# A change to a kernel

A Trainium2 kernel in raw Bass. Each change is traced through the code before it is run; then its result is given, and at the end why.

## The inputs

From the reference program:

~~~python
D_MODEL = 1024
BATCH = 1
SEQ = 1024
DEPTH = 1
DEC_BATCH = 1
DEC_SEQ = 32
PAST_LEN = 128
CHUNK = 64
Q_BLOCK = 128
RMS_EPS = 1e-6
NEG_INF = -1e30
MLA_HEADS = 8
QK_NOPE = 64
QK_ROPE = 32
QK_DIM = QK_NOPE + QK_ROPE
V_DIM = 64
Q_LORA = 256
KV_LORA = 128
ROPE_BASE = 10000.0
ATTN_SCALE = QK_DIM ** -0.5
RWKV_HEADS = 8
RWKV_HEAD = 64
RWKV_DIM = RWKV_HEADS * RWKV_HEAD
W_LORA = 64
A_LORA = 64
G_LORA = 128
LN_X_EPS = 64e-5
N_BRANCH = 2
BRANCH_DIM = 512
MLA_COLS = Q_LORA + KV_LORA + QK_ROPE
RWKV_COLS = 3 * RWKV_DIM + W_LORA + A_LORA + G_LORA
GATE_COLS = N_BRANCH * D_MODEL
IN_COLS = MLA_COLS + RWKV_COLS + GATE_COLS
N_GROUPS = 4
EXPERTS_PER_GROUP = 8
N_EXPERTS = N_GROUPS * EXPERTS_PER_GROUP
EXPERT_FF = 256
TOP_K = 2
MOE_BLOCK = 128
kernel_name = "hybrid_mla_rwkv7_hiermoe_stream_step"
~~~

The reference program's inputs, by name, type and shape:

~~~text
x_prompt: float32 [1, 1024, 1024]
x_sample: float32 [1, 32, 1024]
cache_kv_latent: float32 [1, 1, 128, 128]
cache_k_rope: float32 [1, 1, 128, 32]
state_wkv: float32 [1, 1, 8, 64, 64]
state_shift: float32 [1, 1, 1, 1792]
norm_mix_g: float32 [1, 1024]
w_in: float32 [1, 1024, 4256]
q_norm_g: float32 [1, 256]
w_uq: float32 [1, 256, 8, 96]
kv_norm_g: float32 [1, 128]
w_ukv: float32 [1, 128, 8, 128]
q_head_norm_g: float32 [1, 96]
k_head_norm_g: float32 [1, 96]
rwkv_mu: float32 [1, 1792]
rwkv_w0: float32 [1, 512]
rwkv_w2: float32 [1, 64, 512]
rwkv_a0: float32 [1, 512]
rwkv_a2: float32 [1, 64, 512]
rwkv_g2: float32 [1, 128, 512]
rwkv_k_k: float32 [1, 512]
rwkv_k_a: float32 [1, 512]
rwkv_r_k: float32 [1, 8, 64]
rwkv_lnx_g: float32 [1, 512]
rwkv_lnx_b: float32 [1, 512]
w_out: float32 [1, 2, 512, 1024]
norm_ffn_g: float32 [1, 1024]
w_router_group: float32 [1, 1024, 4]
b_router_group: float32 [1, 4]
w_router_expert: float32 [1, 1024, 4, 8]
b_router_expert: float32 [1, 4, 8]
w_expert_gate: float32 [1, 32, 1024, 256]
w_expert_up: float32 [1, 32, 1024, 256]
w_expert_down: float32 [1, 32, 256, 1024]
~~~

## The kernel

This version passes the check below. Parts that the changes do not touch are left out, as marked.

~~~python
import math
from contextlib import ExitStack
import concourse.bass as bass
from concourse import mybir
F32 = mybir.dt.float32
I32 = mybir.dt.int32
U32 = mybir.dt.uint32
ALU = mybir.AluOpType
ACT = mybir.ActivationFunctionType
AX = mybir.AxisListType.X
P = 128
D = 1024
DC = D // P
SEQ, DEC, PAST = 1024, 32, 128
NPT = SEQ // P
NT = NPT + 1
PAST_TILE = NT
EPS = 1e-6
H, NOPE, ROPE, VD = 8, 64, 32, 64
# ... lines 20 to 22 left out
MLA = QL + KL + ROPE
NEG = -1e30
HB = H // 2
RD, RH = 512, 64
ZC = 1792
ZT = ZC // P
W_LORA = 64
PAIRS = RD // P
# ... lines 31 to 41 left out
START = 1
class InOrder:
    def __init__(self, eng, sem):
        self.eng, self.sem, self.n = eng, sem, 0
# ... lines 46 to 52 left out
def at(x, t):
    s = x[bass.ds(t, 1)]
    names = "bcdef"[:len(s.shape) - 2]
    return s.rearrange("o a " + " ".join(names) + " -> (o a) " + " ".join(names))
# ... lines 57 to 78 left out
def inputs_stage(nc, io, early):
    HK = H * QK // 2
    with ExitStack() as c:
        sb = lambda n, s: c.enter_context(nc.sbuf_tensor("a_" + n, s, F32))
        sems = []
        def sem(n):
            sems.append(c.enter_context(nc.semaphore("a_" + n)))
            return sems[-1]
        banks = [c.enter_context(nc.psum_tensor(f"a_ps{i}", [P, 512], F32)) for i in range(8)]
# ... lines 88 to 102 left out
        hT = [sb(f"hT{j}", [P, DC, P]) for j in range(2)]
# ... lines 104 to 129 left out
        x_in, xT_in, h_stored = ([sem(f"{n}{j}") for j in range(2)] for n in ("x_in", "xT_in", "h_stored"))
        wz_in = [sem(f"wz_in{n}") for n in range(4)]
# ... lines 132 to 141 left out
        def _(sp):
# ... lines 143 to 150 left out
            def store_h(t):
                sp.wait_ge(h_ready, t + 1)
                sp.dma_start(io["hT_d"][t], hT[t % 2][:]).then_inc(h_stored[t % 2], 16)
# ... lines 154 to 168 left out
            def load_for_mixing():
# ... lines 170 to 172 left out
                for dst, src in mixing_consts(early, io):
                    sp.dma_start(dst, src).then_inc(early["consts_in"], 16)
                sp.dma_start(early["zm"][0], io["zm_d"][0]).then_inc(early["zm_in0"], 16)
                sp.dma_start(early["hT"][0][:], io["hT_d"][0]).then_inc(early["hT_in0"], 16)
                sp.dma_start(early["wg"][0][:], io["w_gates"][:, :, 0:512]).then_inc(early["wg_in0"], 16)
# ... lines 178 to 184 left out
            for dst, src in ((wq[:], io["w_uq"]), (trigs[:], io["trig"].rearrange("t p n -> p t n")),
# ... lines 186 to 190 left out
                sp.dma_start(dst, src).then_inc(consts_in, 16)
# ... lines 192 to 230 left out
        def _(dve):
# ... lines 232 to 250 left out
            def shifted(t):
# ... lines 252 to 264 left out
                if t == NT - 1:
                    dve.tensor_copy(zlast[:, 1, :], zt[:, :, DEC]).then_inc(row_kept, 1)
# ... lines 267 to 319 left out
            dve.wait_ge(consts_in, 16 * 8)
# ... lines 321 to 336 left out
        def _(act):
# ... lines 338 to 343 left out
            def copy_p1(t):
                act.wait_ge(p1_done, t + 1)
                act.wait_ge(c_ready, turn(t))
                act.activation(p1[:], banks[P1_BANK][:, 0:MLA], ACT.Copy).then_inc(p1_copied, 1)
# ... lines 348 to 354 left out
            def copy_z(t, n):
# ... lines 356 to 359 left out
                act.activation(z[t % 2][:, g:g + k, 1:], banks[Z_BANKS[n % 2]][:, 0:k * P].rearrange("p (a b) -> p a b", a=k),
                               ACT.Copy).then_inc(z_copied, 1)
            def copy_cT(t):
                act.wait_ge(cT_done, turn(t) + 1)
                a = 2 if t == PAST_T else 0
                act.activation(cT[:, a:, :], banks[C_BANK][:, a * P:3 * P].rearrange("p (a b) -> p a b", b=P),
                               ACT.Copy).then_inc(cT_copied, 1)
# ... lines 367 to 383 left out
            def copy_turned(t):
# ... lines 385 to 387 left out
                for n, (b, h) in enumerate(turned_banks(t)):
                    act.wait_ge(qkT_done, turns_before(t) + n + 1)
                    act.activation(qkT[:, first + h:first + h + 4, :], banks[b][0:QK, :], ACT.Copy).then_inc(qkT_copied, 1)
# ... lines 391 to 490 left out
                turn_heads(t)
def mixing(nc, io, early):
# ... lines 493 to 499 stand in the diff
    there = lambda t: 0 <= t < NT
    with ExitStack() as c:
        sb = lambda n, s: c.enter_context(nc.sbuf_tensor("b_" + n, s, F32))
        sems = []
        def sem(n):
            sems.append(c.enter_context(nc.semaphore("b_" + n)))
            return sems[-1]
# ... lines 507 to 520 stand in the diff
        la = sb("la", [P, P])
        sg = sb("sg", [P, P])
        kk = sb("kk", [P, PAIRS, P])
        kn = sb("kn", [P, PAIRS, P])
# ... lines 525 to 536 left out
        rkk = kn
        tok = [sb(f"tok{j}", [P, 3, RD]) for j in range(2)]
        bon = [sb(f"bon{j}", [P, H]) for j in range(2)]
# ... lines 540 to 555 left out
        (set_done, lora_in, kk_sq, lora_done, gate_done, gate_copied, w_sum, w_sig, a_sum, a_sig, nn_ready, nn_root,
         cs_ready, e_ready, inverse_ready, feats_ready, v_turned, v_copied, rows_done, rows_copied, bon_done, bon_copied, wc_ready,
         gram_done, gram_copied, T_ready, U_ready, low_done, low_copied, merge_done, merged, x_done, x_copied, w_done, w_copied,
         y_done, y_copied, d_done, s_ready, var_ready, var_root, out_ready, ob_stored, state_out, state_stored,
         logits_done, logits_copied, bonus_ready, lower_copied, U_begun, no_logits, dve_step) = (sem(n) for n in (
             "set_done lora_in kk_sq lora_done gate_done gate_copied w_sum w_sig a_sum a_sig nn_ready nn_root "
             "cs_ready e_ready inverse_ready feats_ready v_turned v_copied rows_done rows_copied bon_done bon_copied wc_ready "
             "gram_done gram_copied T_ready U_ready low_done low_copied merge_done merged x_done x_copied w_done w_copied "
# ... lines 564 to 570 stand in the diff
        CONSTS = 11
        def after(eng, sem, n):
# ... lines 573 to 579 stand in the diff
        parts_upto = lambda q: (q // NT * NT - q // NT + q % NT) * DC + q // NT * 2
        fill_upto = lambda s: sum(fill_of(i, k) for i in range(-1, s + 1) for k in range(2 * NL))
        stores_upto = lambda q: 16 * sum(1 if tile_of(i) < LAST else len(QUADS) for i in range(q % 2, q, 2))
        def fill_of(s, k):
            return 3 if s < 0 else FILL_OF[k]
        @block.sync
        def _(sp):
            def load_hT(q):
# ... lines 588 to 596 stand in the diff
                sp.dma_start(zms[n % 2][:], io["zm_d"][n]).then_inc(zm_in[n % 2], 16)
            def store_logits(q):
                sp.wait_ge(logits_copied, q + 1)
                if tile_of(q) < LAST:
                    sp.dma_start(io["gate_d"][tile_of(q), :, unit_of(q), :], logits[q % 2][:]).then_inc(logits_stored[q % 2], 16)
                    return
                for n, rows in enumerate(QUADS):
                    sp.dma_start(io["gate_d"][LAST, 0:DEC, unit_of(q), n * FOLDED:(n + 1) * FOLDED],
                                 logits[q % 2][rows, 0:FOLDED]).then_inc(logits_stored[q % 2], 16)
            for n in range(2):
                sp.dma_start(io["gate_d"][LAST, DEC:, 2 * n:2 * n + 2, :], io["x"][LAST, DEC:, :].rearrange("p (a b) -> p a b", a=2)).then_inc(no_logits, 16)
# ... lines 608 to 613 stand in the diff
                    sp.wait_ge(out_ready, s - 1)
                    sp.dma_start(io["ob_d"][s - 2], y[:]).then_inc(ob_stored, 16)
                for _ in range(6):
                    if q < ITEMS and parts_upto(q + 1) <= fill_upto(s):
# ... lines 618 to 625 stand in the diff
                if s == LAST:
                    sp.wait_ge(bon_done, NT)
                    sp.wait_ge(v_turned, NT)
                    load_head(sp, io, early, 0, 0, early["head_in0"])
# ... lines 630 to 632 left out
            sp.dma_start(io["ob_d"][LAST], y[:]).then_inc(ob_stored, 16)
            sp.wait_ge(state_out, 2)
            sp.dma_start(io["wkv"][1], grown[:]).then_inc(state_stored, 16)
            sp.wait_ge(state_stored, 32)
            sp.wait_ge(ob_stored, 16 * NT)
            for j in range(2):
                sp.wait_ge(logits_stored[j], stores_upto(ITEMS + j))
            sp.wait_ge(no_logits, 32)
        @block.gpsimd
        def _(pool):
            pool.memset(bias[:, 0:1], CENTRE)
            pool.memset(bias[:, 1:2], -CENTRE)
            pool.memset(one[:], 1.0)
# ... lines 646 to 648 left out
        def _(dve):
            step = InOrder(dve, dve_step)
            dve.wait_ge(consts_in, 16 * CONSTS)
            dve.wait_ge(set_done, 1)
            step(dve.tensor_tensor(ident64[:], ident[:, 0:HALF_T], ident[:, HALF_T:], ALU.add))
            col = lambda a, n: spread(a.unsqueeze(2), [P, n, P])
            r_of, k_of = lambda n: zms[n % 2][:, 0:PAIRS], lambda n: zms[n % 2][:, PAIRS:2 * PAIRS]
            heads = lambda a: spread(a.unsqueeze(2), [P, H, RH])
            def keys_squared(n):
                dve.wait_ge(zm_in[n % 2], 16 * (n // 2 + 1))
                after(dve, bon_done, n)
                step(dve.tensor_tensor(kk[:], k_of(n), col(k_k, PAIRS), ALU.mult))
                dve.tensor_tensor(kn[:], kk[:], kk[:], ALU.mult).then_inc(kk_sq, 1)
            def sums(n):
# ... lines 663 to 669 stand in the diff
                for p in range(PAIRS):
                    ins = dve.tensor_tensor_scan(cs[:, p, :], one[:], sig[:, p, :], 0.0, ALU.mult, ALU.add)
                step(ins)
# ... lines 673 to 685 left out
            def scaled_ar(n):
# ... lines 687 to 691 left out
                dve.tensor_tensor(rkk[:], rkk[:], col(r_k, PAIRS), ALU.mult).then_inc(feats_ready, 1)
# ... lines 693 to 735 left out
            def variance(t):
# ... lines 737 to 739 left out
                dve.tensor_scalar(st[:, 1], st[:, 1], 1.0 / RH, GN_EPS, ALU.mult, ALU.add).then_inc(var_ready, 1)
            def bonuses(t):
                dve.wait_ge(v_copied, t + 1)
                dve.wait_ge(bon_copied, t + 1)
# ... lines 744 to 819 left out
        def _(act):
            act.wait_ge(set_done, 1)
            def lora(n):
                act.wait_ge(zm_in[n % 2], 16 * (n // 2 + 1))
# ... lines 824 to 832 left out
            def key_root(n):
                act.wait_ge(nn_ready, n + 1)
                act.activation(kn[:], kn[:], ACT.Sqrt).then_inc(nn_root, 1)
            def decay(n):
# ... lines 837 to 841 left out
                rows = P if n < LAST else DEC
                act.activation(wc[n % 3][:], cs[:, :, rows - 1], ACT.Exp, scale=-KAPPA).then_inc(wc_ready, 1)
            def gate(n):
                act.wait_ge(gate_done, n + 1)
                after(act, out_ready, n - 2)
                act.activation(gs[n % 3][:], banks[C0][:], ACT.Copy).then_inc(gate_copied, 1)
            def values(n):
# ... lines 849 to 851 left out
                act.activation(tok[n % 2][:, 2, :], banks[XD][:], ACT.Copy).then_inc(v_copied, 1)
            def rows(n):
                act.wait_ge(rows_done, n + 1)
                after(act, d_done, n - 1)
                act.activation(tok[n % 2][:, 0, :], banks[C0][:], ACT.Copy)
                act.activation(tok[n % 2][:, 1, :], banks[C1][:], ACT.Copy).then_inc(rows_copied, 1)
# ... lines 858 to 864 stand in the diff
            def copy_w(t):
                act.wait_ge(w_done, t + 1)
                act.activation(W[:], banks[WY][:], ACT.Copy).then_inc(w_copied, 1)
            def copy_lower(t):
# ... lines 869 to 872 left out
                act.activation(U_right[HALF_T:, h:, :], U[t % 2][HALF_T:, 0:h, :], ACT.Copy).then_inc(lower_copied, 1)
            def copy_y(t):
                act.wait_ge(y_done, t + 1)
                after(act, ob_stored, 16 * t)
                act.activation(y[:], banks[WY][:].rearrange("p (h d) -> p h d", h=H), ACT.Copy).then_inc(y_copied, 1)
# ... lines 878 to 881 left out
            def copy_logits():
                q = done[0]
# ... lines 884 to 890 stand in the diff
                    copy_logits()
            issued = 0
# ... lines 893 to 925 left out
        def _(pe):
            pe.wait_ge(consts_in, 16 * CONSTS)
            pe.wait_ge(set_done, 1)
            filled = [0, 0]
            def fill(count):
                for _ in range(count):
                    q, part = filled
                    if q == ITEMS:
                        return
                    u = unit_of(q)
# ... lines 936 to 949 stand in the diff
                        mm.then_inc(logits_done, 1)
            def lora(n):
                pe.wait_ge(lora_in, n + 1)
                after(pe, gram_copied, PAIRS * n)
                for p in range(PAIRS):
                    cols = slice(p * P, (p + 1) * P)
                    pe.matmul(banks[C0][:, cols], wa2[0:W_LORA, cols], la[0:W_LORA, :], start=True, stop=True)
# ... lines 957 to 970 stand in the diff
            def rows(n):
                pe.wait_ge(inverse_ready, n + 1)
                pe.wait_ge(gate_copied, n + 1)
                pe.wait_ge(a_sum, n + 1)
                for p in range(PAIRS):
                    cols = slice(p * P, (p + 1) * P)
                    pe.transpose(banks[C0][:, cols], kt[:, p, :], ident[:])
                    mm = pe.transpose(banks[C1][:, cols], bt[:, p, :], ident[:])
# ... lines 979 to 987 stand in the diff
                    pe.wait_ge(feats_ready, n + 1)
                    pe.wait_ge(rows_copied, n + 1)
                else:
                    pe.wait_ge(gram_copied, PAIRS * n + p)
                for j in range(2):
                    bank = banks[(C0, C1)[j]]
                    f = slice(RH * j, RH * j + RH)
                    pe.matmul(bank[:, 0:2 * P], bt[f, p, :], art[n % 2][f, p, :], start=True, stop=True)
                    mm = pe.matmul(bank[:, 2 * P:], kt[f, p, :], art[n % 2][f, p, :], start=True, stop=True)
                mm.then_inc(gram_done, 1)
# ... lines 998 to 1003 stand in the diff
                    for h in (2 * p, 2 * p + 1):
                        cols = slice(h * RH, (h + 1) * RH)
                        for q in HALVES:
                            mm = pe.matmul(banks[XD][q, cols], M[t % 2][:, h, 1, 0:P][:, q], tok[t % 2][:, 2, cols],
                                           start=False, stop=(h % 2 == 1))
                mm.then_inc(x_done, 1)
            def solved(t):
                pe.wait_ge(x_copied, t + 1)
# ... lines 1012 to 1017 left out
                if t < LAST:
                    pe.wait_ge(lower_copied, t + 1)
                    for h in range(H):
                        cols = slice(h * RH, (h + 1) * RH)
                        mm = pe.matmul(banks[WY][HALF_T:, cols], U_right[:, h, :], X[:, cols], start=True, stop=True)
                mm.then_inc(w_done, 1)
            def state(t):
# ... lines 1025 to 1030 stand in the diff
                        pe.matmul(banks[XD][q, cols], tok[t % 2][0:real, 1, cols], W[0:real, cols], start=True, stop=False)
                    for q, cols in heads:
                        mm = pe.matmul(banks[XD][q, cols], tok[t % 2][0:real, 0, cols], tok[t % 2][0:real, 2, cols],
# ... lines 1034 to 1113 left out
def load_head(sp, io, early, h, j, sem):
    head = lambda x: x[:, :, bass.ds(h, 1), :]
    sp.dma_start(early["qT"][j], head(io["qT_d"][0:NT]).rearrange("t d o n -> d t (o n)")).then_inc(sem, 16)
    sp.dma_start(early["kT"][j], head(io["kT_d"]).rearrange("t d o n -> d t (o n)")).then_inc(sem, 16)
    sp.dma_start(early["v"][j], head(io["v_d"]).rearrange("t p o n -> p t (o n)")).then_inc(sem, 16)
def attention(nc, io, keep, early):
    STEPS = NT
    with ExitStack() as c:
        sb = lambda n, s: c.enter_context(nc.sbuf_tensor("c_" + n, s, F32))
        sems = []
        def sem(n):
            sems.append(c.enter_context(nc.semaphore("c_" + n)))
            return sems[-1]
        ps = lambda n, s: c.enter_context(nc.psum_tensor("c_" + n, s, F32))
# ... lines 1128 to 1133 stand in the diff
        probs = [sb(f"probs{i}", [P, NPT * P]) for i in range(2)]
        probsT = sb("probsT", [P, NPT, P])
        top = sb("top", [P, 2])
# ... lines 1137 to 1139 left out
        (const_in, score_done, score_free, top_ready, exp_done, turn_done, turn_dve, turn_act, probs_free, pv_done, acc_copied,
         total_free, dve_step) = (sem(n) for n in (
             "const_in score_done score_free top_ready exp_done turn_done turn_dve turn_act probs_free pv_done acc_copied "
             "total_free dve_step").split())
# ... lines 1144 to 1149 stand in the diff
        keys = [[(k, P) for k in range(i + 1)] for i in range(NPT)] + [[(PAST_TILE, P), (NPT, DEC)]]
        width = [sum(n for _, n in ks) for ks in keys]
        ROUND = 2 * STEPS
        ROUNDS = H // 2
        head_of = lambda p: p // STEPS % 2
        TILE_ORDER = (NPT - 1, 0, NPT - 2, 1, NPT - 3, 2, NPT - 4, NPT, 3)
        tile_of = lambda p: TILE_ORDER[p % STEPS]
# ... lines 1157 to 1163 left out
        def _(sp):
            def load(u, j):
                load_head(sp, io, early, u * 2 + j, j, head_in[j])
            def body(u, ahead):
                for j in range(2):
                    part = bass.ds(u * 2 + j, 1)
                    sp.dma_start(keep["wo"][:, part, :], io["w_out"][:, part, :]).then_inc(keep["branch_weights_in"], 16)
                    sp.wait_ge(acc_copied, ROUND * u + STEPS * (j + 1) + START)
                    sp.dma_start(io["oa_d"][:, :, bass.ds(u * 2 + j, 1), :].rearrange("t p o n -> p t (o n)"),
# ... lines 1173 to 1180 stand in the diff
                             (begun["places"][:], io["places"].partition_broadcast(P)), (begun["nobody"][:], io["nobody"])):
                sp.dma_start(dst, src).then_inc(keep["begun_in"]["consts"], 16)
            sp.dma_start(begun["gate0"][:], io["gate_d"][0]).then_inc(keep["begun_in"]["gate"], 16)
# ... lines 1184 to 1191 stand in the diff
            def maximum(u, p):
                b, s = p % 2, tile_of(p)
                sc = score[b][:].rearrange("p a n -> p (a n)")
                dve.wait_ge(score_done, ROUND * u + p + 1 + START)
                if s < NPT:
                    step(dve.memset(sc[0:64, width[s] - 64:width[s]], NEG))
                dve.tensor_reduce(top[:, b:b + 1], sc[:, 0:width[s]], AX, ALU.max, negate=True).then_inc(top_ready, 1)
            def body(u, ahead):
                step.lap()
                for p in range(ROUND):
# ... lines 1202 to 1208 left out
                    else:
                        step(dve.tensor_copy(probsT[:, 0, :], turned[0][:, 0:P]))
                        dve.tensor_copy(probsT[0:DEC, 1, :], turned[0][0:DEC, P:2 * P]).then_inc(turn_dve, 1)
# ... lines 1212 to 1225 left out
        def _(act):
# ... lines 1227 to 1239 left out
            def body(u, ahead):
                for p in range(ROUND):
                    if p + 1 < ROUND + ahead:
                        exponential(u, p + 1)
                    n = len(keys[tile_of(p)])
                    G = ROUND * u + p
                    if n > 4:
# ... lines 1247 to 1252 stand in the diff
        def _(pe):
            pe.wait_ge(const_in, 16 + START)
            def scores(u, p):
                b, s, j = p % 2, tile_of(p), head_of(p)
                if p % STEPS == 0:
# ... lines 1258 to 1268 left out
            def body(u, ahead):
                for p in range(ROUND):
# ... lines 1271 to 1277 left out
                    for n, (_, m) in enumerate(keys[s]):
                        mm = pe.transpose(turned[n // 4][0:m, n % 4 * P:(n % 4 + 1) * P], probs[b][:, n * P:n * P + m], ident[:])
                        if n == 3 and wide:
                            mm.then_inc(turn_done, 1)
# ... lines 1282 to 1287 stand in the diff
                    pe.sem_inc(probs_free, 1)
                    pe.wait_ge(acc_copied, G + START)
                    for n, (k, m) in enumerate(keys[s]):
# ... lines 1291 to 1299 stand in the diff
        sb = lambda n, s, d=F32: c.enter_context(nc.sbuf_tensor("d_" + n, s, d))
        sems = []
        def sem(n):
            sems.append(c.enter_context(nc.semaphore("d_" + n)))
            return sems[-1]
        banks = [c.enter_context(nc.psum_tensor(f"d_ps{i}", [P, 512], F32)) for i in range(8)]
        wo, begun = keep["wo"], keep["begun"]
        wr, br, ident, before, g_ffn, count_up, real, token, places, nobody = (begun[n] for n in "wr br ident before g_ffn count_up real token places nobody".split())
        ones = sb("ones", [P, P])
        gate = [begun["gate0"]] + [sb(f"gate{j}", [P, UNITS, 512]) for j in range(1, 2)]
# ... lines 1310 to 1336 left out
        (set_done, oT_done, oT_copied, sig_done, proj_done, mixed_done, x_done, x_sq,
         ms_ready, rms_root, h2_ready, h2T_done, h2T_copied, lg_done, lg_copied, neg_top, g_sum, d_ready, d_sig, both_ready,
         count_done, counted, told_ready, table_done, rows_known, index_set, index_seen, dve_step) = (sem(n) for n in (
# ... lines 1340 to 1342 left out
        logits_in, o_in, h2_stored = ([sem(f"{n}{j}") for j in range(2)] for n in ("logits_in", "o_in", "h2_stored"))
        x_in, x_stored = ([sem(f"{n}{j}") for j in range(3)] for n in ("x_in", "x_stored"))
        consts_in, logits_in[0], x_in[0], o_in[0] = (keep["begun_in"][n] for n in ("consts", "gate", "x", "o"))
# ... lines 1346 to 1350 left out
        def after(eng, sem, n):
            if n > 0:
                eng.wait_ge(sem, n)
        @block.sync
        def _(sp):
# ... lines 1356 to 1361 left out
            def load_logits(t):
                after(sp, x_done, t - 1)
                sp.dma_start(gate[t % 2][:], io["gate_d"][t]).then_inc(logits_in[t % 2], 16)
# ... lines 1365 to 1379 left out
            for t in range(NT):
                if 1 <= t <= WB_EARLY:
                    e = t - 1
                    sp.dma_start(keep["wgu"][e][:], io["w_gate_up"][ORDER[e]]).then_inc(keep["weights_in"][f"up_in{e}"], 16)
                    sp.dma_start(keep["wd"][e][:], io["w_down"][ORDER[e]]).then_inc(keep["weights_in"][f"down_in{e}"], 16)
# ... lines 1385 to 1397 left out
        def _(pool):
# ... lines 1399 to 1407 left out
            for e in range(EARLY):
# ... lines 1409 to 1411 left out
                pool.indirect_dma_start(xg[e][:], None, io["h2_d"].rearrange("t p n -> (t p) n"),
                                        bass.IndirectOffsetOnAxis(ap=index[e][:, 0:1], axis=0),
                                        bounds_check=NT * P - 1, oob_is_err=False).then_inc(keep["gathered"][f"x_in{e}"], 16)
        @block.vector
        def _(dve):
# ... lines 1417 to 1421 left out
            def unit(t, u):
# ... lines 1423 to 1426 left out
                dve.wait_ge(proj_done, UNITS * t + u + 1)
                dve.tensor_tensor(m[:], gate[t % 2][:, u, :], banks[2 + u][:], ALU.mult).then_inc(mixed_done, 1)
                dve.wait_ge(mixed_done, UNITS * t + u + 1)
# ... lines 1430 to 1434 left out
            def norm(n):
                col = ms[:, n:n + 1]
                dve.wait_ge(x_sq, n + 1)
                dve.tensor_scalar(col, col, 1.0 / D, EPS, ALU.mult, ALU.add).then_inc(ms_ready, 1)
# ... lines 1439 to 1442 left out
                dve.scalar_tensor_tensor(h2[n % 2][:], x[n % 3][:], col, g_ffn[:], ALU.mult, ALU.mult).then_inc(h2_ready, 1)
# ... lines 1444 to 1500 left out
            dve.wait_ge(consts_in, 16 * CONSTS)
# ... lines 1502 to 1525 left out
        def _(act):
            def copy_oT(t):
                act.wait_ge(oT_done, t + 1)
                after(act, proj_done, UNITS * (t - 1))
                act.activation(oT[t % 2][:, 0:HB, :], banks[0][:].rearrange("p (a b) -> p a b", b=P), ACT.Copy).then_inc(oT_copied, 1)
            def sigmoid(t):
                act.wait_ge(logits_in[t % 2], 16 * (t // 2 + 1))
                act.activation(gate[t % 2][:], gate[t % 2][:], ACT.Sigmoid).then_inc(sig_done, 1)
# ... lines 1534 to 1538 left out
            def copy_h2T(n):
                act.wait_ge(h2T_done, n + 1)
                act.activation(h2T[:, 0:4, :], banks[6][:].rearrange("p (a b) -> p a b", b=P), ACT.Copy).then_inc(h2T_copied, 1)
# ... lines 1542 to 1564 left out
        def _(pe):
            pe.wait_ge(consts_in, 16 * CONSTS)
            pe.wait_ge(keep["branch_weights_in"], 16 * H)
# ... lines 1568 to 1628 left out
def experts(nc, io, keep):
# ... lines 1630 to 1634 left out
    with ExitStack() as c:
        sb = lambda n, s, d=F32: c.enter_context(nc.sbuf_tensor("f_" + n, s, d))
        sems = []
        def sem(n):
            sems.append(c.enter_context(nc.semaphore("f_" + n)))
            return sems[-1]
        ps = lambda n: c.enter_context(nc.psum_tensor("f_" + n, [P, 512], F32))
# ... lines 1642 to 1680 left out
        ident_in, const_in, table_set, entries_ready, slot_in, one_set, plan_ready, dve_step = (sem(n) for n in (
            "ident_in const_in table_set entries_ready slot_in one_set plan_ready dve_step").split())
        s = {n: sem(n) for n in names}
        o = {n: sem("o_" + n) for n in names + ["up_in0", "down_in0", "weight_set", "y_seen", "add_seen"]}
# ... lines 1685 to 1760 left out
        def _(sp):
            def work(n):
                e = sp.value_load(plan[0:1, bass.ds(n, 1)], min_val=0, max_val=NE - 1)
                sp.wait_ge(o["down_done"], n + START)
                sp.dma_start(wgu[0][:], at(io["w_gate_up"], e)).then_inc(o["up_in0"], 16)
                sp.dma_start(wd[0][:], at(io["w_down"], e)).then_inc(o["down_in0"], 16)
# ... lines 1767 to 1787 left out
        def _(pool):
# ... lines 1789 to 1806 left out
            def work(n):
                pool.wait_ge(o["turn_done"], n + START)
                pool.tensor_copy(oindex[:], slot[:, bass.ds(n, 1), 0]).then_inc(o["index_set"], 1)
# ... lines 1810 to 1841 left out
        def _(dve):
            step = InOrder(dve, dve_step)
            def work(n):
                dve.wait_ge(o["y_dve"], n + START)
                dve.wait_ge(o["y_act"], n + START)
                dve.tensor_copy(weight[:], slot[:, bass.ds(n, 1), 1]).then_inc(o["weight_set"], 1)
# ... lines 1848 to 1913 left out
        def _(act):
            copy = lambda dst, src: act.activation(dst, src, ACT.Copy)
            def work(n):
# ... lines 1917 to 1921 left out
                act.activation(y[0][:, 0:512], down[0][0:CAP, :], ACT.Copy, scale=weight[:, 0:1]).then_inc(o["y_act"], 1)
            copy_turned(act, copy, s, 0, 0, None, 0, "turn_act")
            copy_turned(act, copy, s, 1, 1, None, 0, "turn_act")
            for e in range(NE):
# ... lines 1926 to 1930 left out
                act.activation(y[e % 2][:, 0:512], down[0][0:CAP, :], ACT.Copy, scale=weights[:, ORDER[e]:ORDER[e] + 1]).then_inc(s["y_act"], 1)
# ... lines 1932 to 1949 left out
def layer(nc, io):
    with ExitStack() as c:
        sb = lambda n, s, d=F32: c.enter_context(nc.sbuf_tensor(n, s, d))
        gathered = {n: c.enter_context(nc.semaphore(n)) for n in (
            "scattered", "x_in0", "x_in1", "x_in2", "x_in3", "o_x_in0", "added0", "added1", "o_added")}
        branch_weights_in = c.enter_context(nc.semaphore("branch_weights_in"))
        upto_attention = c.enter_context(ExitStack())
        upto_mixing = c.enter_context(ExitStack())
        right = lambda s, n, shape: s.enter_context(nc.sbuf_tensor("r_" + n, shape, F32, side="right"))
        zm = right(upto_attention, "zm", [P, 2, ZT * P])
        flat = zm[:].rearrange("p a b -> p (a b)")
        view = lambda rows, a, k: flat[0:rows, a:a + k[0] * k[1]].rearrange("p (x y) -> p x y", y=k[1])
        early = dict(
# ... lines 1963 to 1974 stand in the diff
        upto_mixing.close()
        keep = dict(
            run=sb("run", [P, NE]),
# ... lines 1978 to 1984 left out
            weights_in={f"{w}_in{j}": c.enter_context(nc.semaphore(f"{w}_in{j}")) for w in ("up", "down") for j in range(WB)},
# ... lines 1986 to 1988 left out
        with ExitStack() as upto_merge:
            keep["wo"] = upto_merge.enter_context(nc.sbuf_tensor("wo", [P, 2 * HB, D], F32))
            keep["begun"] = {n: upto_merge.enter_context(nc.sbuf_tensor("m_" + n, [P] + s, F32)) for n, s in (
                ("wr", [DC, RT]), ("br", [RT]), ("ident", [P]), ("before", [P]), ("g_ffn", [D]), ("count_up", [NE]), ("real", [1]), ("token", [NT]), ("places", [CAP]), ("nobody", [NE]),
                ("gate0", [4, 512]), ("x0", [D]), ("o0", [2, H * VD]))}
            keep["begun_in"] = {n: upto_merge.enter_context(nc.semaphore("m_" + n)) for n in ("consts", "gate", "x", "o")}
# ... lines 1995 to 1998 left out
def lay_out(inputs):
# ... lines 2000 to 2028 left out
    return dict(
# ... lines 2030 to 2040 left out
        same_head=(f // RH == r // RH).astype(np.float32),
# ... lines 2042 to 2044 left out
        w_gates=chunks(np.ascontiguousarray(w_in[:, MLA + ZC:])), w_out=chunks(i["w_out"][0].reshape(2 * RD, D)),
# ... lines 2046 to 2060 left out
def kernel(**inputs):
# ... lines 2062 to 2066 left out
    io = {n: nc.dram_tensor(n, a.shape, mybir.dt.from_np(a.dtype), kind="ExternalInput").ap() for n, a in arrays.items()}
    for n, s in OUTPUTS.items():
        io[n] = nc.dram_tensor(n, s, F32, kind="ExternalOutput").ap()
    for n, s in SCRATCH.items():
        io[n] = nc.dram_tensor(n, s, F32, kind="Internal").ap()
# ... lines 2072 to 2074 left out
    rows = {n: np.asarray(got[n])[0:NT].reshape(NT * P, -1) for n in ("out", "lat", "kpe")}
# ... lines 2076 to 2085 left out
~~~

## The check

Each version is built for the chip and then run in the instruction-level simulator with its race detector on. The run must end, and the outputs must be finite and agree with the reference within bounds. A version can fail by a data race, a semaphore race, a deadlock, NaN or inf, wrong values, a read of memory that it has not written, or a refusal by the build. The simulator fills memory that was never written with NaN and refuses most reads of bytes that still belong to an earlier tile.

## Change 1, to the kernel above

~~~diff
--- before.py
+++ after.py
@@ -493,7 +493,7 @@
     LEVELS = (2, 4, 8, 16, 32, 64)
     NL = len(LEVELS)
     TURNED = sum(2 * w <= 32 for w in LEVELS)
-    UNITS, UW = 4, 512
+    UNITS, UW = 3, 512
     ITEMS = UNITS * NT
     LAST = NT - 1
     levels_of = lambda t: NL if t < LAST else sum(w < DEC for w in LEVELS)
@@ -507,14 +507,15 @@
         solve = c.enter_context(nc.psum_tensor("b_solve", [P, 2, 512], F32))
         banks = {i: c.enter_context(nc.psum_tensor(f"b_ps{i}", [P, 512], F32)) for i in range(2, 8)}
         paired = lambda i: banks[i][:].rearrange("p (a b) -> p a b", a=PAIRS)
-        NORMS, XD, WY, C0, C1, FILL = range(2, 8)
+        XD, WY, C0, C1 = range(2, 6)
+        FILLS = (6, 7)
         HALVES = (slice(0, P // 2), slice(P // 2, P))
         HALF_T, Q = P // 2, P // 4
         slot_of = lambda h, g: h if g == 0 else (h + H // 2) % H
         wa2, g2, ident, vecs, ln, same_head, causal, first, merge_mask, state_given = (early["consts"][n] for n in (
             "wa2 g2 ident vecs ln same_head causal first merge_mask state_given").split())
         w0, a0, k_k, k_a, r_k = (vecs[:, ZT + PAIRS * n:ZT + PAIRS * (n + 1)] for n in range(5))
-        wg = [early["wg"][0], sb("wg1", [P, DC, UW])]
+        wg = [early["wg"][0], sb("wg1", [P, DC, UW]), sb("wg2", [P, DC, UW])]
         hT = [early["hT"][0], sb("hT1", [P, DC, P])]
         logits = [sb(f"logits{j}", [P, UW]) for j in range(2)]
         zms = early["zm"]
@@ -564,7 +565,8 @@
              "y_done y_copied d_done s_ready var_ready var_root out_ready ob_stored state_out state_stored "
              "logits_done logits_copied bonus_ready lower_copied U_begun no_logits dve_step").split())
         logits_stored = [sem("logits_stored0"), sem("logits_stored1")]
-        zm_in, hT_in, wg_in = ([early[f"{n}0"], sem(f"{n}1")] for n in ("zm_in", "hT_in", "wg_in"))
+        zm_in, hT_in = ([early[f"{n}0"], sem(f"{n}1")] for n in ("zm_in", "hT_in"))
+        wg_in = [early["wg_in0"], sem("wg_in1"), sem("wg_in2")]
         consts_in = early["consts_in"]
         c.callback(give_back, nc, sems)
         block = c.enter_context(nc.Block())
@@ -573,7 +575,7 @@
             if n > 0:
                 eng.wait_ge(sem, n)
         unit_of, tile_of = lambda q: q // NT, lambda q: q % NT
-        FILL_OF = (2, 2, 3, 2, 3, 2, 3, 4, 2, 1, 2, 2)
+        FILL_OF = (1, 1, 2, 2, 2, 2, 2, 3, 1, 1, 1, 2)
         QUADS = [slice(DEC * n, DEC * n + DEC) for n in range(P // DEC)]
         FOLDED = UW // len(QUADS)
         parts_of = lambda q: DC if tile_of(q) < LAST else 2
@@ -588,9 +590,12 @@
                 after(sp, logits_done, q - 1)
                 sp.dma_start(hT[q % 2][:], io["hT_d"][tile_of(q)]).then_inc(hT_in[q % 2], 16)
             def load_wg(u):
-                after(sp, logits_done, (u - 1) * NT)
                 col = u % 2 * D + u // 2 * UW
-                sp.dma_start(wg[u % 2][:], io["w_gates"][:, :, col:col + UW]).then_inc(wg_in[u % 2], 16)
+                if u == UNITS:
+                    sp.wait_ge(logits_done, NT)
+                    sp.dma_start(wg[0][:], io["w_gates"][:, :, col:col + UW]).then_inc(early["wg_last_in"], 16)
+                    return
+                sp.dma_start(wg[u][:], io["w_gates"][:, :, col:col + UW]).then_inc(wg_in[u], 16)
             def load_zm(n):
                 after(sp, bon_done, n - 1)
                 after(sp, v_turned, n - 1)
@@ -608,6 +613,7 @@
             load_hT(1)
             load_zm(1)
             load_wg(1)
+            load_wg(2)
             q = 0
             for s in range(-1, NT + 1):
                 if s >= 2:
@@ -618,8 +624,8 @@
                         store_logits(q)
                         if q + 2 < ITEMS:
                             load_hT(q + 2)
-                        if tile_of(q) == LAST and unit_of(q) + 2 < UNITS:
-                            load_wg(unit_of(q) + 2)
+                        if q == NT:
+                            load_wg(UNITS)
                         q += 1
                 if s + 3 < NT:
                     load_zm(s + 3)
@@ -663,7 +669,7 @@
                 dve.wait_ge(lora_done, n + 1)
                 dve.tensor_tensor(sig[:], paired(C0), col(w0, PAIRS), ALU.add).then_inc(w_sum, 1)
                 dve.tensor_tensor(av[:], paired(C1), col(a0, PAIRS), ALU.add).then_inc(a_sum, 1)
-                dve.tensor_scalar(kn[:], paired(NORMS), 1e-24, None, ALU.max).then_inc(nn_ready, 1)
+                dve.tensor_scalar(kn[:], paired(XD), 1e-24, None, ALU.max).then_inc(nn_ready, 1)
             def decays(n):
                 dve.wait_ge(w_sig, n + 1)
                 after(dve, wc_ready, n)
@@ -858,7 +864,7 @@
             def bonus_factors(n):
                 act.wait_ge(bon_done, n + 1)
                 after(act, bonus_ready, n - 1)
-                act.activation(bon[n % 2][:], banks[NORMS][:, 0:H], ACT.Copy).then_inc(bon_copied, 1)
+                act.activation(bon[n % 2][:], banks[XD][:, 0:H], ACT.Copy).then_inc(bon_copied, 1)
             def copy_x(t):
                 act.wait_ge(x_done, t + 1)
                 act.activation(X[:], banks[XD][:], ACT.Copy).then_inc(x_copied, 1)
@@ -884,7 +890,7 @@
                 act.wait_ge(logits_done, q + 1)
                 after(act, logits_stored[q % 2], stores_upto(q))
                 n = UW if tile_of(q) < LAST else FOLDED
-                act.activation(logits[q % 2][:, 0:n], banks[FILL][:, 0:n], ACT.Copy).then_inc(logits_copied, 1)
+                act.activation(logits[q % 2][:, 0:n], banks[FILLS[q % 2]][:, 0:n], ACT.Copy).then_inc(logits_copied, 1)
                 done[0] += 1
             def copy_logits_upto(matmuls):
                 while done[0] < ITEMS and parts_upto(done[0] + 1) <= matmuls:
@@ -936,14 +942,14 @@
                     if part == 0:
                         pe.wait_ge(hT_in[q % 2], 16 * (q // 2 + 1))
                         if tile_of(q) == 0:
-                            pe.wait_ge(wg_in[u % 2], 16 * (u // 2 + 1))
-                        after(pe, logits_copied, q)
+                            pe.wait_ge(wg_in[u], 16)
+                        after(pe, logits_copied, q - 1)
                     for k in range(DC * part // parts_of(q), DC * (part + 1) // parts_of(q)):
                         if tile_of(q) < LAST:
-                            mm = pe.matmul(banks[FILL][:], hT[q % 2][:, k, :], wg[u % 2][:, k, :], start=(k == 0), stop=(k == DC - 1))
+                            mm = pe.matmul(banks[FILLS[q % 2]][:], hT[q % 2][:, k, :], wg[u][:, k, :], start=(k == 0), stop=(k == DC - 1))
                             continue
                         for n, rows in enumerate(QUADS):
-                            mm = pe.matmul(banks[FILL][rows, 0:FOLDED], hT[q % 2][:, k, 0:DEC], wg[u % 2][:, k, n * FOLDED:(n + 1) * FOLDED],
+                            mm = pe.matmul(banks[FILLS[q % 2]][rows, 0:FOLDED], hT[q % 2][:, k, 0:DEC], wg[u][:, k, n * FOLDED:(n + 1) * FOLDED],
                                            start=(k == 0), stop=(k == DC - 1), tile_position=(0, DEC * n))
                     filled[:] = (q, part + 1) if part + 1 < parts_of(q) else (q + 1, 0)
                     if filled[1] == 0:
@@ -957,14 +963,16 @@
                     pe.matmul(banks[C1][:, cols], wa2[W_LORA:, cols], zms[n % 2][W_LORA:, 12, :], start=True, stop=True)
                 pe.wait_ge(kk_sq, n + 1)
                 after(pe, bon_copied, n)
+                after(pe, x_copied, n - 1)
                 for p in range(PAIRS):
-                    mm = pe.matmul(banks[NORMS][:, p * P:(p + 1) * P], same_head[:], kn[:, p, :], start=True, stop=True)
+                    mm = pe.matmul(banks[XD][:, p * P:(p + 1) * P], same_head[:], kn[:, p, :], start=True, stop=True)
                 mm.then_inc(lora_done, 1)
             def gate(n):
                 pe.wait_ge(w_sum, n + 1)
                 pe.matmul(banks[C0][:], sg[:], g2[:], start=True, stop=True).then_inc(gate_done, 1)
             def values(n):
                 after(pe, s_ready, n - 1)
+                pe.wait_ge(nn_ready, n + 1)
                 for p in range(PAIRS):
                     mm = pe.transpose(banks[XD][:, p * P:(p + 1) * P], zms[n % 2][:, 2 * PAIRS + p, :], ident[:])
                 mm.then_inc(v_turned, 1)
@@ -979,9 +987,9 @@
                 mm.then_inc(rows_done, 1)
             def bonus_factors(n):
                 pe.wait_ge(feats_ready, n + 1)
-                pe.wait_ge(nn_ready, n + 1)
+                pe.wait_ge(v_copied, n + 1)
                 for p in range(PAIRS):
-                    mm = pe.matmul(banks[NORMS][:, 2 * p:2 * p + 2], rkk[:, p, :], same_head[:, 0:P:RH], start=True, stop=True)
+                    mm = pe.matmul(banks[XD][:, 2 * p:2 * p + 2], rkk[:, p, :], same_head[:, 0:P:RH], start=True, stop=True)
                 mm.then_inc(bon_done, 1)
             def products(n, p):
                 if p == 0:
@@ -998,6 +1006,7 @@
             def right_side(t):
                 after(pe, s_ready, t)
                 pe.wait_ge(v_copied, min(t + 2, NT))
+                pe.wait_ge(bon_copied, min(t + 2, NT))
                 for p in range(PAIRS):
                     for q in HALVES:
                         pe.matmul(banks[XD][q, p * P:(p + 1) * P], art[t % 2][:, p, 0:P][:, q], S[t % 2][:, p, :], start=True, stop=False)
@@ -1025,6 +1034,7 @@
                 real = P if t < LAST else DEC
                 pe.wait_ge(w_copied, t + 1)
                 pe.wait_ge(rows_copied, t + 1)
+                pe.wait_ge(nn_ready, min(t + 3, NT))
                 for p in range(PAIRS):
                     heads = [(q, slice((2 * p + j) * RH, (2 * p + j + 1) * RH)) for j, q in enumerate(HALVES)]
                     for q, cols in heads:
@@ -1128,6 +1138,13 @@
         score = [ps(f"score{i}", [P, 2, 512]) for i in range(2)]
         turned = [ps(f"turned{i}", [P, 512]) for i in range(2)]
         acc = ps("acc", [P, 512])
+        fill = ps("fill", [P, 512])
+        UNIT, UW = 3, 512
+        QUADS = [slice(DEC * n, DEC * n + DEC) for n in range(P // DEC)]
+        FOLDED = UW // len(QUADS)
+        hT = [sb(f"hT{j}", [P, DC, P]) for j in range(2)]
+        logits = sb("logits", [P, UW])
+        wg = early["wg"][0]
         ident = sb("ident", [P, P])
         qT, kT, v = early["qT"], early["kT"], early["v"]
         qT[1], kT[1], v[1] = sb("qT1", [QK, NT, P])[:], sb("kT1", [QK, NT + 1, P])[:], sb("v1", [P, NT + 1, VD])[:]
@@ -1144,6 +1161,8 @@
         head_in = [early["head_in0"], sem("head_in1")]
         HEAD_START = (0, START)
         out_stored = [sem("out_stored0"), sem("out_stored1")]
+        fill_done, fill_copied = sem("fill_done"), sem("fill_copied")
+        hT_in, logits_stored = ([sem(f"{n}{j}") for j in range(2)] for n in ("hT_in", "logits_stored"))
         begun = keep["begun"]
         prime(nc, [s for s in sems if not s.name.endswith("_step")] + list(keep["weights_in"].values()))
         block = c.enter_context(nc.Block())
@@ -1173,8 +1192,19 @@
                                  out[j][:]).then_inc(out_stored[j], 16)
                     if ahead:
                         load(u + 1, j)
+                    sp.wait_ge(fill_copied, u * 2 + j + 1 + START)
+                    sp.dma_start(io["gate_d"][bass.ds(u * 2 + j, 1), :, UNIT:, :].rearrange("o p a n -> (o p) (a n)"),
+                                 logits[:]).then_inc(logits_stored[j], 16)
+                    if ahead:
+                        load_hT(u * 2 + 2 + j, j)
+                    elif j == 0:
+                        load_hT(NPT, 0)
+            def load_hT(n, j):
+                sp.dma_start(hT[j][:], at(io["hT_d"], n)).then_inc(hT_in[j], 16)
             sp.dma_start(ident[:], io["ident"]).then_inc(const_in, 16)
+            load_hT(0, 0)
             load(0, 1)
+            load_hT(1, 1)
             for dst, src in ((begun["ident"][:], io["ident"]), (begun["wr"][:], io["w_router"]), (begun["br"][:], io["b_router"].partition_broadcast(P)),
                              (begun["before"][:], io["causal"][:, 0:P]), (begun["g_ffn"][:], io["norm_ffn_g"].partition_broadcast(P)),
                              (begun["count_up"][:], io["count_up"].partition_broadcast(P)), (begun["real"][:], io["real"]), (begun["token"][:], io["token"]),
@@ -1184,8 +1214,12 @@
             sp.dma_start(begun["x0"][:], io["x"][0]).then_inc(keep["begun_in"]["x"], 16)
             sp.dma_start(begun["o0"][:, 1, :], io["ob_d"][0].rearrange("p h d -> p (h d)")).then_inc(keep["begun_in"]["o"], 16)
             rounds(sp, body)
+            sp.wait_ge(fill_copied, NT + START)
+            for n, rows in enumerate(QUADS):
+                sp.dma_start(io["gate_d"][NPT, 0:DEC, UNIT, n * FOLDED:(n + 1) * FOLDED], logits[rows, 0:FOLDED]).then_inc(logits_stored[0], 16)
             for j in range(2):
                 sp.wait_ge(out_stored[j], 16 * ROUNDS + START)
+                sp.wait_ge(logits_stored[j], 16 * (ROUNDS + len(QUADS) * (1 - j)) + START)
         @block.vector
         def _(dve):
             step = InOrder(dve, dve_step)
@@ -1247,6 +1281,15 @@
                         act.wait_ge(turn_done, 2 * G + 2 + START)
                         act.wait_ge(pv_done, G + START)
                         act.activation(probsT[:, 4:n, :], turned[1][:, 0:(n - 4) * P], ACT.Copy).then_inc(turn_act, 1)
+                    if p % STEPS == STEPS - 1:
+                        j = head_of(p)
+                        act.wait_ge(fill_done, u * 2 + j + 1 + START)
+                        act.wait_ge(logits_stored[1 - j], 16 * (u + j) + START)
+                        act.activation(logits[:], fill[:], ACT.Copy).then_inc(fill_copied, 1)
+                if not ahead:
+                    act.wait_ge(fill_done, NT + START)
+                    act.wait_ge(logits_stored[1], 16 * ROUNDS + START)
+                    act.activation(logits[:, 0:FOLDED], fill[:, 0:FOLDED], ACT.Copy).then_inc(fill_copied, 1)
             exponential(0, 0)
             rounds(act, body)
         @block.tensor
@@ -1282,6 +1325,7 @@
                     mm.then_inc(turn_done, 1 if wide else 2)
                     if p + 2 < ROUND + ahead:
                         scores(u, p + 2)
+                    gate_part(u, j, p % STEPS)
                     pe.wait_ge(turn_dve, G + 1 + START)
                     if wide:
                         pe.wait_ge(turn_act, wide_before(u, p) + 1 + START)
@@ -1291,9 +1335,28 @@
                         for q in (slice(0, P // 2), slice(P // 2, P)):
                             mm = pe.matmul(acc[q, 0:VD], probsT[0:m, n, q], v[j][0:m, k, :], start=(n == 0), stop=(n == len(keys[s]) - 1))
                     mm.then_inc(pv_done, 1)
+            def gate_part(u, j, k):
+                if k == DC:
+                    return
+                if k == 0:
+                    pe.wait_ge(hT_in[j], 16 * u + 16 + START)
+                    pe.wait_ge(fill_copied, u * 2 + j + START)
+                mm = pe.matmul(fill[:], hT[j][:, k, :], wg[:, k, :], start=(k == 0), stop=(k == DC - 1))
+                if k == DC - 1:
+                    mm.then_inc(fill_done, 1)
+            def last_gates():
+                pe.wait_ge(hT_in[0], 16 * (ROUNDS + 1) + START)
+                pe.wait_ge(fill_copied, NPT + START)
+                for k in range(DC):
+                    for n, rows in enumerate(QUADS):
+                        mm = pe.matmul(fill[rows, 0:FOLDED], hT[0][:, k, 0:DEC], wg[:, k, n * FOLDED:(n + 1) * FOLDED],
+                                       start=(k == 0), stop=(k == DC - 1), tile_position=(0, DEC * n))
+                mm.then_inc(fill_done, 1)
+            pe.wait_ge(early["wg_last_in"], 16)
             scores(0, 0)
             scores(0, 1)
             rounds(pe, body)
+            last_gates()
 def merge(nc, io, keep):
     UNITS = 4
     with ExitStack() as c:
@@ -1963,12 +2026,12 @@
             zm=[zm[:, j].rearrange("p (a b) -> p a b", b=P) for j in range(2)],
             qT=[view(QK, 0, (NT, P)), None], kT=[view(QK, NT * P, (NT + 1, P)), None],
             v=[view(P, (2 * NT + 1) * P, (NT + 1, VD)), None],
-            wg=[right(upto_mixing, "wg0", [P, DC, 512])],
+            wg=[right(upto_attention, "wg0", [P, DC, 512])],
             hT=[right(upto_mixing, "hT0", [P, DC, P])],
             consts={n: right(upto_mixing, n, [P] + s) for n, s in (
                 ("wa2", [RD]), ("g2", [RD]), ("ident", [P]), ("vecs", [ZT + 5 * PAIRS]), ("ln", [2, RD]), ("same_head", [P]),
                 ("causal", [2 * P]), ("first", [2, P]), ("merge_mask", [5, P // 4]), ("state_given", [PAIRS, P]))},
-            **{n: c.enter_context(nc.semaphore("r_" + n)) for n in ("consts_in", "zm_in0", "hT_in0", "wg_in0", "head_in0")},
+            **{n: c.enter_context(nc.semaphore("r_" + n)) for n in ("consts_in", "zm_in0", "hT_in0", "wg_in0", "head_in0", "wg_last_in")},
         )
         inputs_stage(nc, io, early)
         mixing(nc, io, early)
~~~

### Trace

1. Hunks in order.
- Mixing: `UNITS` goes 4 to 3 (`ITEMS` 27). Bank names become XD=2, WY=3, C0=4, C1=5, and `FILLS=(6,7)`. `wg` gets a third buffer `wg2`. `wg_in` becomes three semaphores, and `FILL_OF` is lowered.
- Mixing sync: `load_wg(u)` loads `wg[u]` once. `load_wg(UNITS)` loads unit 3's columns into `wg[0]` on `wg_last_in` when q == NT.
- Mixing DVE, ACT, PE: norms and bonus factors move to XD. Fill banks alternate by q%2. New waits are `x_copied n-1`, `nn_ready n+1`, `v_copied n+1`, `bon_copied min(t+2,NT)` and `nn_ready min(t+3,NT)`.
- Attention: new bank `fill`, `hT` x2, `logits`, and semaphores `fill_done`, `fill_copied`, `hT_in`, `logits_stored`. Unit 3 of `gate_d` is computed and stored here.
- Layer: `wg0` moves to `upto_attention`, and `wg_last_in` is added.

2. Fill counts in mixing. One unit has 8*8+2 = 66 parts, so three have 198. `FILL_OF` sums to 1+1+2+2+2+2+2+3+1+1+1+2 = 20. `fill_upto(8)` = 3*12 + 9*20 = 216, which is at least 198. `parts_upto(27)` = (27-3+0)*8+3*2 = 198. All items fit by step 8.

3. Are the fill banks reused safely? Item q uses bank 6+q%2 and waits `after(pe, logits_copied, q - 1)`. For q=2 this is `logits_copied >= 1`, so item 0 has been copied. The ACT copy of q reads `FILLS[q % 2]` after `logits_done >= q+1`, so PE is then in the other bank. Closed.

4. wg buffers. `wg[u]` for u=0,1,2 is loaded once and waits 16 on its own semaphore. The reload of `wg[0]` waits `logits_done >= 9`, after items 0..8, the only users. Its columns are 3%2*1024 + 1*512 = 1536..2047, unit 3. Correct.

5. XD sharing. For n=t+2, the norms wait `x_copied >= t+1`, so X(t) has left the bank. `state(t)` waits `nn_ready >= t+3`, so the norms have been read. `values(t+2)` waits `s_ready >= t+1` and `nn_ready >= t+3`. `bonus_factors` waits `v_copied >= t+3`. `right_side(t+1)` waits `v_copied` and `bon_copied >= t+3`. The cycle is X(t), norms(t+2), S(t), values(t+2), bonus(t+2), X(t+1), each handover guarded.
Start: n=0 has empty waits; n=1 norms wait `bon_copied >= 1`. At the end min(...,NT) caps the counts. Does the program order place norms(t+2) between right_side(t) and state(t)? The driving loops are left out; the printed waits fit that order.

6. Right-side stack. The dict evaluates `wg` before `hT` and `consts`, so `wg0` lies just beyond `zm`, and closing `upto_mixing` pops only later entries. `wg2` adds 16 KiB in mixing. Attention gains 16 KiB of retained wg0, 8 KiB of hT and 2 KiB of logits. The totals cannot be formed from the printed lines.

7. Attention PSUM: score 2*2 banks, turned 2, acc 1, fill 1 = 8. It fits exactly. Each matmul output is at most 512 fp32, within one bank.

8. Attention semaphores, START=1. All new ones pass through `sem`, so `prime` covers them. `wg_last_in` is not primed and is waited at a plain 16, matching one DMA.
First trip: PE waits `hT_in[0] >= 17` and `fill_copied >= 1`. The eighth part (p=7) increments `fill_done` to 2. ACT at p=8 waits 2, and `logits_stored[1] >= 1`. SP waits `fill_copied >= 2`, stores, then loads hT tile 2 into slot 0.
Middle trip, u=1, j=1: ACT waits `fill_done >= 5` and `logits_stored[0] >= 33`; stores of tiles 0 and 2 give 33.
Last: `hT_in[0]` has loads 0,2,4,6,8 = 80+1, matching 16*5+1. `logits_stored[0]` ends at 64+64+1, matching 16*(4+4)+1, and `[1]` at 65. No hang.

9. Last tile: four quads write `fill[rows, 0:128]` on all 128 partitions in separate 32-partition quadrants, so each quadrant's start flag clears only its own bits, in line with the Trainium skill's PSUM page on zero regions. ACT reads 128 columns after `fill_done >= 10`. Good.

10. Who reads unit 3 of `gate_d`, and when? Mixing now stores `gate_d[tile, :, unit_of(q), :]` only for units 0..2. Its `no_logits` stores reach unit 3 only on rows DEC: of LAST. Tile 0, unit 3 therefore has no writer by the end of mixing. The first writer is the attention body at u=0, j=0, after `sp.wait_ge(fill_copied, u * 2 + j + 1 + START)`.

11. The attention sync block still issues `sp.dma_start(begun["gate0"][:], io["gate_d"][0])` between the constants and `x0`, before `rounds(sp, body)`. The diff leaves it there. `gate0` is `[4, 512]`, so all four units are read. On SP the load is issued before the loop that first writes unit 3, and that write also needs eight fill parts and an ACT copy. So 128 x 512 elements of an Internal tensor are read before any store.

12. Is the tile reloaded later? In merge, `gate = [begun["gate0"]] + ...` and `logits_in[0]` is the preload's `begun_in["gate"]`. `sigmoid(0)` waits 16 on it, the preload's own count. Whether tile 0 is loaded again is in left-out lines, but a later load cannot undo the early read.

13. No wait stands between the same pair either: the preload reads unit 3 of tile 0, and the later store of those bytes is on the same queue. SP never waits on `begun_in["gate"]` in the printed lines. The Trainium skill's DMA page states that DMAs on the same engine or queue are ordered only through a completion semaphore. So no completion wait orders this read of `gate_d[0]` against the write, which comes only with the store, many instructions later.

14. Weighing. The mixing and attention handovers hold by the printed waits. The fault is the preload of `gate_d[0]`, which is certain on every schedule. Its first expression is a read of DRAM never written. A race against the later store would come second. The forecast is a failure by reading unwritten memory, with a data race the nearest alternative.

Verdict before the run: it reads memory that it has not written, or goes out of bounds (chance of passing: 4 in 100).

### Result

The version deadlocked.

~~~text
DeadlockException: Deadlock detected!
simulate(): machine quiescent with 5 timeline(s) still parked — deadlock:
  The program has branches, so an instruction said to be still to come may never run.
  Core 0: SP is stuck at I-3075 (EventSemaphore, just after kernel.py:641): b_logits_stored1 (Sem215) is 256 and must be >= 320. Everything found on this core that adds to it has run; SP I-3050 (DMACopy, kernel.py:606) is the last in program order.
  Core 0: DVE is stuck at I-8478 (EventSemaphore, just after kernel.py:763): barrier_Pool_Activation_PE_DVE_SP_release (Sem97) is 0 and must be >= 1. PL I-8483 (EventSemaphore) would add 4, but comes 1 instruction after I-8482, where PL is stuck; 7 more instructions would add to it.
  Core 0: PL is stuck at I-8482 (EventSemaphore, just after kernel.py:653): barrier_Pool_Activation_PE_DVE_SP_gather (Sem96) is 3 and must be >= 4. SP I-8479 (Drain, just before kernel.py:70) would add 1, but comes 2 instructions after I-3075, where SP is stuck; 28 more instructions would add to it.
  Core 0: PE is stuck at I-8476 (EventSemaphore, just after kernel.py:1055): barrier_Pool_Activation_PE_DVE_SP_release (Sem97) is 0 and must be >= 1. PL I-8483 (EventSemaphore) would add 4, but comes 1 instruction after I-8482, where PL is stuck; 7 more instructions would add to it.
  Core 0: ACT is stuck at I-8474 (EventSemaphore, just after kernel.py:886): barrier_Pool_Activation_PE_DVE_SP_release (Sem97) is 0 and must be >= 1. PL I-8483 (EventSemaphore) would add 4, but comes 1 instruction after I-8482, where PL is stuck; 7 more instructions would add to it.
~~~

## Trying a fix

SP parks at the closing `sp.wait_ge(logits_stored[j], stores_upto(ITEMS + j))`, `j` = 1. `stores_upto(q)` sums over `range(q % 2, q, 2)`, so its argument needs the parity of `j`. With `UNITS` = 3, `ITEMS` is 27: `j` = 1 asks for the even items (12 single stores and items 8 and 26 at four each, 320), while semaphore 1 gets the odd ones (12 and item 17 at four, 256). `j` = 0 waits only 256 of its 320. The repair needs arguments 28 and 27; 29 would count item 27, which does not exist. The same closing count in attention is right. The `gate0` preload that steps 10 to 13 found still lies behind this deadlock; it moves behind attention's last `logits_stored` waits, where unit 3 of tile 0 has landed.

~~~diff
--- before.py
+++ after.py
@@ -643,5 +643,5 @@
             sp.wait_ge(ob_stored, 16 * NT)
             for j in range(2):
-                sp.wait_ge(logits_stored[j], stores_upto(ITEMS + j))
+                sp.wait_ge(logits_stored[j], stores_upto(ITEMS + (ITEMS + j) % 2))
             sp.wait_ge(no_logits, 32)
         @block.gpsimd
@@ -1211,5 +1211,4 @@
                              (begun["places"][:], io["places"].partition_broadcast(P)), (begun["nobody"][:], io["nobody"])):
                 sp.dma_start(dst, src).then_inc(keep["begun_in"]["consts"], 16)
-            sp.dma_start(begun["gate0"][:], io["gate_d"][0]).then_inc(keep["begun_in"]["gate"], 16)
             sp.dma_start(begun["x0"][:], io["x"][0]).then_inc(keep["begun_in"]["x"], 16)
             sp.dma_start(begun["o0"][:, 1, :], io["ob_d"][0].rearrange("p h d -> p (h d)")).then_inc(keep["begun_in"]["o"], 16)
@@ -1221,4 +1220,5 @@
                 sp.wait_ge(out_stored[j], 16 * ROUNDS + START)
                 sp.wait_ge(logits_stored[j], 16 * (ROUNDS + len(QUADS) * (1 - j)) + START)
+            sp.dma_start(begun["gate0"][:], io["gate_d"][0]).then_inc(keep["begun_in"]["gate"], 16)
         @block.vector
         def _(dve):
~~~

The closing waits become 320 for slot 0 and 256 for slot 1, exactly what is stored, so mixing ends. The moved preload follows every store of `gate_d`, and merge still waits 16 on its semaphore, whose count is unchanged. No space is added. The remaining risk is in attention and merge, which this run never reached: their new counts agree on paper, but loop helpers and some merge loads are left out. A pass is likely. Chance of passing: 82 in 100.

The patched version passed the check.

The run confirms that mixing now ends and that attention and merge pass with the moved preload; the patched version was not run on a chip. The patch cures both faults and keeps the change. The two repairs were not run separately. The preload gives up its overlap with attention's rounds: it waits for every gate store, although attention's store of tile 0, the first of them, would do. It could stand in SP's last body, behind a wait for that store.

## Why change 1 failed

The deciding rule comes from the code: a wait above the sum of all increments is never met. `store_logits` picks its semaphore by `q % 2`, and `stores_upto(q)` counts items of q's own parity, so `ITEMS + j` fits semaphore j only while `ITEMS` is even. The old 36 protected the line. By the same arithmetic a chip would hang too (not run).

The second fault's rule is that a load must follow the completion of the stores whose data it takes; before the change mixing had stored all four units.

The trace in hindsight. Step 1 gave `ITEMS` as 27, and step 2 carried it only into the fill counts. No step visited `stores_upto(ITEMS + j)`, an unchanged line fed by the changed constant. Step 14's "The mixing and attention handovers hold by the printed waits" thus assumed the block's end without counting it; step 8 did such a closing count, but for attention only. Evaluating `q % 2` for q = 27 and 28 would have shown the swapped parities.

Steps 10 to 12 found a second defect, the early load of `begun["gate0"]`. The failing version never got that far, so no run shows it. Step 14's claim that this preload is the fault and "certain on every schedule" was wrong as a forecast of the run, because mixing must end before attention begins and that mixing never ends. Step 13 states its ordering rule too broadly: within one ring, a later packet's write does come after an earlier packet's read. Nothing but a completion wait would order these two SP DMAs' packets across engines. The moved load waits for the store's completion, which orders the two.

To carry over. When a change alters a loop count, evaluate every unchanged wait formula that uses it, the block's closing waits included; where a count selects by parity and semaphores alternate by `q % 2`, compare each semaphore's final total with its wait for the new parity.
